# Expert-phase rework: whole-tile weight loads, a new placement of block counts, a single PSUM tag for gathers, earlier residual and norm rows, and new scratch buffers

A Trainium2 kernel in Tile, reviewed for correctness before it was run.

## The reference

~~~python
import jax, jax.numpy as jnp
from jax import lax
import numpy as np
D_MODEL = 1024
BATCH = 1
SEQ = 256
DEPTH = 1
GMLP_WIDTH = D_MODEL
GMLP_GROUPS = 4
GMLP_CHUNK = 128
N_HEADS = 8
HEAD_DIM = D_MODEL // N_HEADS
ATTN_WIDTH = N_HEADS * HEAD_DIM
MOBA_BLOCK = 256
MOBA_TOPK = 3
MOBA_QCHUNK = 16
N_EXPERTS = 32
TOP_K = 4
D_EXPERT = D_MODEL
SWIGLU_LIMIT = 7.0
SWIGLU_ALPHA = 1.702
MOE_BLOCK = 256
LN_EPS = 1e-5
DEEPNORM_ALPHA = (2 * DEPTH) ** 0.25
DEEPNORM_BETA = (8 * DEPTH) ** -0.25
IN_SPLITS = (GMLP_WIDTH, GMLP_WIDTH, ATTN_WIDTH, ATTN_WIDTH, ATTN_WIDTH, D_MODEL, D_MODEL)
IN_COLS = sum(IN_SPLITS)
kernel_name = "hybrid_gmlp_moba_moe_deepnorm"
def layer_norm(x, g, b):
    xf = x.astype(jnp.float32)
    mu = jnp.mean(xf, axis=-1, keepdims=True)
    var = jnp.mean(jnp.square(xf - mu), axis=-1, keepdims=True)
    y = (xf - mu) * lax.rsqrt(var + LN_EPS)
    return (y * g.astype(jnp.float32) + b.astype(jnp.float32)).astype(x.dtype)
def chunked_spatial_gating(u, v, w_s, b_s, ln_g, ln_b):
    B, S, _ = u.shape
    C = GMLP_CHUNK
    nc = S // C
    gd = GMLP_WIDTH // GMLP_GROUPS
    v = layer_norm(v, ln_g, ln_b).reshape(B, nc, C, GMLP_GROUPS, gd)
    causal = jnp.tril(jnp.ones((C, C), dtype=bool))
    w = jnp.where(causal[None], w_s, jnp.zeros_like(w_s))
    vs = jnp.einsum('gts,bcsgd->bctgd', w, v) + b_s.T[None, None, :, :, None]
    return u * vs.reshape(B, S, GMLP_WIDTH)
def moba_attention(q, k, v):
    B, H, S, dh = q.shape
    L = MOBA_BLOCK
    nb = -(-S // L)
    Sp = nb * L
    padw = ((0, 0), (0, 0), (0, Sp - S), (0, 0))
    q = jnp.pad(q, padw)
    k = jnp.pad(k, padw)
    v = jnp.pad(v, padw)
    kb = k.reshape(B, H, nb, L, dh)
    vb = v.reshape(B, H, nb, L, dh)
    k_mean = jnp.mean(kb.astype(jnp.float32), axis=3)
    gate = jnp.einsum('bhsd,bhnd->bhsn', q.astype(jnp.float32), k_mean)
    q_blk = jnp.arange(Sp) // L
    past = jnp.arange(nb)[None, :] < q_blk[:, None]
    gate = jnp.where(past, gate, -jnp.inf)
    topk = min(MOBA_TOPK, nb)
    _, sel = lax.top_k(gate, topk)
    sel_ok = sel < q_blk[:, None]
    scale = dh ** -0.5
    QC = MOBA_QCHUNK
    bi = jnp.arange(B)[:, None, None, None]
    hi = jnp.arange(H)[None, :, None, None]
    def query_chunk(c):
        s0 = c * QC
        qc = lax.dynamic_slice_in_dim(q, s0, QC, axis=2)
        idx = lax.dynamic_slice_in_dim(sel, s0, QC, axis=2)
        ok = lax.dynamic_slice_in_dim(sel_ok, s0, QC, axis=2)
        k_sel = kb[bi, hi, idx]
        v_sel = vb[bi, hi, idx]
        own = s0 // L
        k_own = lax.dynamic_index_in_dim(kb, own, axis=2, keepdims=False)
        v_own = lax.dynamic_index_in_dim(vb, own, axis=2, keepdims=False)
        s_sel = jnp.einsum('bhqd,bhqnld->bhqnl', qc, k_sel).astype(jnp.float32) * scale
        s_sel = jnp.where(ok[..., None], s_sel, -jnp.inf)
        s_own = jnp.einsum('bhqd,bhld->bhql', qc, k_own).astype(jnp.float32) * scale
        causal = (own * L + jnp.arange(L))[None, :] <= (s0 + jnp.arange(QC))[:, None]
        s_own = jnp.where(causal, s_own, -jnp.inf)
        s_all = jnp.concatenate([s_sel.reshape(B, H, QC, topk * L), s_own], axis=-1)
        p = jax.nn.softmax(s_all, axis=-1).astype(v.dtype)
        p_sel = p[..., :topk * L].reshape(B, H, QC, topk, L)
        p_own = p[..., topk * L:]
        return (jnp.einsum('bhqnl,bhqnld->bhqd', p_sel, v_sel)
                + jnp.einsum('bhql,bhld->bhqd', p_own, v_own))
    outs = lax.map(query_chunk, jnp.arange(Sp // QC))
    out = outs.transpose(1, 2, 0, 3, 4).reshape(B, H, Sp, dh)
    return out[:, :, :S]
def moe_ffn(h, w_router, b_router, w_up, b_up, w_down, b_down):
    B, S, D = h.shape
    x = h.reshape(-1, D)
    T = x.shape[0]
    F = D_EXPERT
    M = MOE_BLOCK
    logits = (x @ w_router).astype(jnp.float32) + b_router.astype(jnp.float32)
    top_val, top_idx = lax.top_k(logits, TOP_K)
    gate = jax.nn.softmax(top_val, axis=-1)
    A = T * TOP_K
    R = (-(-A // M)) * M + N_EXPERTS * M
    flat_e = top_idx.reshape(-1)
    flat_tok = jnp.arange(A, dtype=jnp.int32) // TOP_K
    flat_w = gate.reshape(-1)
    order = jnp.argsort(flat_e)
    e_sorted = flat_e[order]
    counts = jnp.bincount(flat_e, length=N_EXPERTS)
    padded = (counts + M - 1) // M * M
    start = jnp.cumsum(counts) - counts
    pend = jnp.cumsum(padded)
    pstart = pend - padded
    dest = pstart[e_sorted] + jnp.arange(A) - start[e_sorted]
    row_tok = jnp.zeros((R,), jnp.int32).at[dest].set(flat_tok[order])
    row_w = jnp.zeros((R,), jnp.float32).at[dest].set(flat_w[order])
    n_blocks = R // M
    block_e = jnp.minimum(jnp.searchsorted(pend, jnp.arange(n_blocks) * M, side='right'),
                          N_EXPERTS - 1)
    def expert_block(args):
        e, tok = args
        xe = x[tok]
        gu = xe @ w_up[e] + b_up[e]
        g = jnp.minimum(gu[:, :F], SWIGLU_LIMIT)
        u = jnp.clip(gu[:, F:], -SWIGLU_LIMIT, SWIGLU_LIMIT)
        act = (u + 1.0) * (g * jax.nn.sigmoid(SWIGLU_ALPHA * g))
        return act @ w_down[e] + b_down[e]
    y = lax.map(expert_block, (block_e, row_tok.reshape(n_blocks, M)))
    y = y.reshape(R, D) * row_w[:, None].astype(y.dtype)
    out = jnp.zeros_like(x).at[row_tok].add(y)
    return out.reshape(B, S, D)
def setup_inputs(seed: int = 0) -> dict:
    key = jax.random.key(seed)
    ks = jax.random.split(key, 24)
    f32 = jnp.float32
    def nrm(k, shape, scale):
        return jax.random.normal(k, shape, f32) * scale
    D, L, E, F = D_MODEL, DEPTH, N_EXPERTS, D_EXPERT
    C, G = GMLP_CHUNK, GMLP_GROUPS
    return {
        "x": nrm(ks[0], (BATCH, SEQ, D), 1.0),
        "ln_in_g": 1.0 + nrm(ks[1], (D,), 0.02),
        "ln_in_b": nrm(ks[2], (D,), 0.02),
        "w_in": nrm(ks[3], (L, D, IN_COLS), D ** -0.5),
        "gmlp_ln_g": 1.0 + nrm(ks[4], (L, GMLP_WIDTH), 0.02),
        "gmlp_ln_b": nrm(ks[5], (L, GMLP_WIDTH), 0.02),
        "w_spatial": nrm(ks[6], (L, G, C, C), C ** -0.5),
        "b_spatial": 1.0 + nrm(ks[7], (L, G, C), 0.02),
        "w_branch_a": nrm(ks[8], (L, GMLP_WIDTH, D), GMLP_WIDTH ** -0.5),
        "w_branch_b": nrm(ks[9], (L, ATTN_WIDTH, D), ATTN_WIDTH ** -0.5),
        "w_out": nrm(ks[10], (L, D, D), DEEPNORM_BETA * D ** -0.5),
        "ln_mix_g": 1.0 + nrm(ks[11], (L, D), 0.02),
        "ln_mix_b": nrm(ks[12], (L, D), 0.02),
        "w_router": nrm(ks[13], (L, D, E), D ** -0.5),
        "b_router": nrm(ks[14], (L, E), 0.01),
        "w_up": nrm(ks[15], (L, E, D, 2 * F), D ** -0.5),
        "b_up": nrm(ks[16], (L, E, 2 * F), 0.01),
        "w_down": nrm(ks[17], (L, E, F, D), DEEPNORM_BETA * F ** -0.5),
        "b_down": nrm(ks[18], (L, E, D), 0.01),
        "ln_ffn_g": 1.0 + nrm(ks[19], (L, D), 0.02),
        "ln_ffn_b": nrm(ks[20], (L, D), 0.02),
    }
def reference(x, ln_in_g, ln_in_b, w_in, gmlp_ln_g, gmlp_ln_b, w_spatial, b_spatial,
              w_branch_a, w_branch_b, w_out, ln_mix_g, ln_mix_b, w_router, b_router,
              w_up, b_up, w_down, b_down, ln_ffn_g, ln_ffn_b):
    B, S, D = x.shape
    offsets = list(np.cumsum(IN_SPLITS)[:-1])
    h = layer_norm(x, ln_in_g, ln_in_b)
    for l in range(DEPTH):
        p = h @ w_in[l]
        u_a, v_a, q, k, v, g_a, g_b = jnp.split(p, offsets, axis=-1)
        y_a = chunked_spatial_gating(jax.nn.gelu(u_a, approximate=False),
                                     jax.nn.gelu(v_a, approximate=False),
                                     w_spatial[l], b_spatial[l], gmlp_ln_g[l], gmlp_ln_b[l])
        def heads(t):
            return t.reshape(B, S, N_HEADS, HEAD_DIM).transpose(0, 2, 1, 3)
        y_b = moba_attention(heads(q), heads(k), heads(v))
        y_b = y_b.transpose(0, 2, 1, 3).reshape(B, S, ATTN_WIDTH)
        merged = (jax.nn.sigmoid(g_a) * (y_a @ w_branch_a[l])
                  + jax.nn.sigmoid(g_b) * (y_b @ w_branch_b[l]))
        h = layer_norm(DEEPNORM_ALPHA * h + merged @ w_out[l], ln_mix_g[l], ln_mix_b[l])
        f = moe_ffn(h, w_router[l], b_router[l], w_up[l], b_up[l], w_down[l], b_down[l])
        h = layer_norm(DEEPNORM_ALPHA * h + f, ln_ffn_g[l], ln_ffn_b[l])
    return h
_drawn_inputs = setup_inputs
def setup_inputs(seed=0):
    import zlib
    import numpy as np
    out = dict(_drawn_inputs(seed))
    spreads = {}
    factors = {'gmlp_ln_g': 74.075,
     'gmlp_ln_b': 79.767,
     'b_spatial': 58.538,
     'b_router': 3.477,
     'b_up': 8.0,
     'b_down': 8.0,
     'ln_ffn_g': 23.04,
     'ln_ffn_b': 23.807}
    for name, (base, spread) in spreads.items():
        noise = np.random.default_rng([zlib.crc32(name.encode()), seed]).standard_normal(out[name].shape)
        drawn = base * np.exp(spread * noise) if base else spread * noise
        out[name] = __import__('jax').numpy.asarray(drawn.astype(out[name].dtype))
    for name, factor in factors.items():
        out[name] = (out[name] * factor).astype(out[name].dtype)
    return out
~~~

## The kernel before

This version passed the check below.

Parts that the change does not touch are left out, as marked.

~~~python
from contextlib import ExitStack
import concourse.bass as bass
import concourse.tile as tile
from concourse import mybir
from concourse._compat import with_exitstack
FT = mybir.dt.float32
FR = mybir.dt.float32r
BF = mybir.dt.bfloat16
I32 = mybir.dt.int32
U32 = mybir.dt.uint32
AF = mybir.ActivationFunctionType
OP = mybir.AluOpType
AX = mybir.AxisListType
PSUM = bass.MemoryType.PSUM
P = 128
D = 1024
T = 2
NC = 8
H = 8
HD = 128
G = 4
NE = 32
TOPK = 4
CAP = 32
LATE = 30
W1, W2, W3 = 3, 6, 4
POOL_U = (0, 1, 3)
MS = {mybir.EngineType.PE}
STARTS = {mybir.EngineType.PE, mybir.EngineType.DVE, mybir.EngineType.Activation}
TRIPLE = (8, 10, 12)
BLOCKS = [2, 2] + [3 if p in TRIPLE else 2 - p % 2 for p in range(2, NE)]
N2, N3 = 15, 3
GRP = 8
NOV = 32
NB = NE + NOV
EPS = 1e-5
LIMIT = 7.0
SW_ALPHA = 1.702
ALPHA = 2.0 ** 0.25
@with_exitstack
def tile_kernel(ctx: ExitStack, tc: tile.TileContext, x, ln_in_g, ln_in_b, w_in, gmlp_ln_g, gmlp_ln_b,
# ... lines 42 to 44 left out
    keep = ctx.enter_context(tc.tile_pool(name="keep", bufs=1))
    ringp = ctx.enter_context(tc.tile_pool(name="ring", bufs=1))
    small = ctx.enter_context(tc.tile_pool(name="small", bufs=2))
    s1 = ExitStack()
    bank = {"pool": s1.enter_context(tc.tile_pool(name="psum1", bufs=1, space=PSUM)), "mm": 4, "tp": 2, "at": 2}
    def ps_mm():
        return bank["pool"].tile([P, 512], FT, name="mm", bufs=bank["mm"])
    def ps_tp():
        return bank["pool"].tile([P, 512], FT, name="tp", bufs=bank["tp"])
    def ps_at():
        return bank["pool"].tile([P, 512], FT, name="at", bufs=bank["at"])
    def bcast(src, n):
        return bass.AP(tensor=src.tensor, offset=src.offset, ap=[[0, P], [1, n]])
    x_t = x[0].rearrange("(t p) d -> p t d", p=P)
    out_t = out[0].rearrange("(t p) d -> p t d", p=P)
    R = [ringp.tile([P, 8192], FT, name=f"R{i}") for i in range(4)]
    xn = keep.tile([P, T, D], FT, name="xn")
    acc = keep.tile([P, T, D], FT, name="acc")
    for t in range(T):
        nc.sync.dma_start(xn[:, t], x_t[:, t])
    ident = keep.tile([P, P], FT, name="ident")
    nc.vector.memset(ident, 1.0)
    nc.gpsimd.affine_select(ident, ident, pattern=[[-1, P]], compare_op=OP.is_equal, fill=0.0, base=0,
                            channel_multiplier=1)
    mhalf = keep.tile([P, 1], FT, name="mhalf")
    nc.vector.memset(mhalf, -0.5)
    lnrow = keep.tile([2 * NC, P], FT, name="lnrow")
    nc.scalar.dma_start(lnrow[:NC], ln_in_g.rearrange("(c p) -> c p", p=P))
    nc.scalar.dma_start(lnrow[NC:], ln_in_b.rearrange("(c p) -> c p", p=P))
    lm = keep.tile([P, 2, NC], FT, name="lm")
    wr = keep.tile([P, NC, NE], FT, name="wr")
    rb = keep.tile([P, NE], FT, name="rb")
    bup_h = keep.tile([P, 512], FR, name="bup_h")
    bup_l = keep.tile([P, 512], FR, name="bup_l")
    def sub(r, lo, shape):
        n = shape[0] * shape[1] if len(shape) == 2 else shape[0]
        v = R[r][:, lo:lo + n]
# ... lines 82 to 106 left out
    mats = [wi[:, 1024:2048], wi[:, 0:1024], wi[:, 2048:3072], wi[:, 3072:4096], wi[:, 4096:5120],
            wi[:, 5120:6144], w_branch_a[0], wi[:, 6144:7168], w_branch_b[0], w_out[0]]
    names = ["va", "ua", "q", "k", "v", "ga", "A", "gb", "B", "O"]
    n_pieces = 2 * len(mats)
    def load_piece(i):
        src = mats[i // 2][:, (i % 2) * 512:(i % 2) * 512 + 512].rearrange("(c p) n -> p c n", p=P)
        dst = piece_v[i % 3]
        if i == 0:
            for j in range(4):
                nc.sync.dma_start(dst[:, 2 * j:2 * j + 2], src[:, 2 * j:2 * j + 2])
        else:
            nc.sync.dma_start(dst, src)
    wu = w_up[0].rearrange("e (p c) n -> e p (c n)", c=NC)
    wd = w_down[0].rearrange("e (h p c) n -> e p h (c n)", h=2, c=NC // 2)
    steps = []
    for p in range(NE):
        before_it = [("d", p - 1)] if p and p < NE - 1 else []
        steps += before_it + [("a", p)] if BLOCKS[p] > 2 else [("a", p)] + before_it
        steps.append(("b", p))
    steps += [("d", NE - 2), ("d", NE - 1)]
    order = [(p, k + h) for k, p in steps for h in "01"]
    i = order.index((2, "a0"))
    order[i:i + 4] = order[i + 2:i + 4] + order[i:i + 2]
    ring = {}
    expert_at = {0: 0, 1: 1}
    dyn = {}
    def half(slot):
        return R[slot // 2][:, slot % 2 * 4096:slot % 2 * 4096 + 4096]
    def load_next(slot):
        if len(ring) == len(order):
            return
        p, k = order[len(ring)]
        ring[p, k] = slot
        if p not in expert_at:
            expert_at[p] = nc.values_load(dyn["ids"][0:1, p:p + 1], engines=[mybir.EngineType.SP], min_val=0,
                                          max_val=NE - 1)
        e, h = expert_at[p], int(k[1])
        if k[0] == "d":
            src = wd[e][:, h] if isinstance(e, int) else wd[bass.ds(e, 1)].rearrange("o p h n -> (o p) h n")[:, h]
        else:
            src = wu[e] if isinstance(e, int) else wu[bass.ds(e, 1)].rearrange("o p n -> (o p) n")
            lo = 8192 * (k[0] == "b") + 4096 * h
            src = src[:, lo:lo + 4096]
        cuts = 4 if len(ring) == len(order) else 1
        w = 4096 // cuts
        for j in range(cuts):
            nc.sync.dma_start(half(slot)[:, j * w:(j + 1) * w], src[:, j * w:(j + 1) * w])
    for i in range(3):
        load_piece(i)
    sp1 = s1.enter_context(tc.tile_pool(name="s1", bufs=1))
    nc.sync.dma_start(ws_raw, w_spatial[0].rearrange("g t s -> t g s"))
    nc.sync.dma_start(bs_raw, b_spatial[0])
    nc.sync.dma_start(gmlp_gb[:, 0], bcast(gmlp_ln_g, D))
    nc.sync.dma_start(gmlp_gb[:, 1], bcast(gmlp_ln_b, D))
    nc.sync.dma_start(lnin_gb[:, 0], bcast(ln_in_g, D))
    nc.sync.dma_start(lnin_gb[:, 1], bcast(ln_in_b, D))
    nc.sync.dma_start(lm[:, 0], ln_mix_g[0].rearrange("(p c) -> p c", c=NC))
    nc.sync.dma_start(lm[:, 1], ln_mix_b[0].rearrange("(p c) -> p c", c=NC))
    nc.sync.dma_start(wr, w_router[0].rearrange("(p c) e -> p c e", c=NC))
    nc.sync.dma_start(rb, bcast(b_router[0], NE))
    nc.sync.dma_start(bup, b_up[0].rearrange("e (n f) -> (e n) f", f=512))
    mask1 = sp1.tile([P, 256], FT, name="mask1")
    nc.gpsimd.memset(mask1, 0.0)
    nc.gpsimd.affine_select(mask1, mask1, pattern=[[-1, 256]], compare_op=OP.is_ge, fill=-3.0e38, base=128,
                            channel_multiplier=1)
    hTh = sp1.tile([P, NC, 256], FR, name="hTh")
    hTl = sp1.tile([P, NC, 256], FR, name="hTl")
    yTh = sp1.tile([P, NC, 256], FR, name="yTh")
    yTl = sp1.tile([P, NC, 256], FR, name="yTl")
    def ln_stats(src):
        st = small.tile([P, 2, 6], FT, name="st")
        for j in range(2):
            nc.vector.bn_stats(st[:, j], src[:, j * 512:(j + 1) * 512])
        mv = small.tile([P, 4], FT, name="mv")
        nc.vector.bn_aggr(mv[:, 0:2], st)
        nc.vector.tensor_scalar(mv[:, 2:3], mv[:, 1:2], EPS, None, op0=OP.add)
        nc.gpsimd.tensor_tensor(mv[:, 3:4], mv[:, 2:3], mhalf, op=OP.pow)
        def finish(dst):
            nc.vector.tensor_scalar(dst, src, mv[:, 0:1], mv[:, 3:4], op0=OP.subtract, op1=OP.mult)
        return finish
    def ln_norm(src, dst):
        ln_stats(src)(dst)
    def split_psum(ps, hi, lo):
        nc.scalar.activation(hi, ps, AF.Copy)
        nc.vector.tensor_tensor(lo, ps, hi.bitcast(FT), op=OP.subtract)
    lnc = sp1.tile([P, 2, NC], FT, name="lnc")
# ... lines 193 to 209 left out
    bsT = sp1.tile([P, G], FT, name="bsT")
    def constants():
        iota = dict(allow_small_or_imprecise_dtypes=True)
        k = {}
        k["iota_e"] = keep.tile([P, NE], FT, name="iota_e")
        nc.gpsimd.iota(k["iota_e"], pattern=[[1, NE]], base=0, channel_multiplier=0, **iota)
        k["iota_s"] = keep.tile([P, 3 * CAP], FT, name="iota_s")
        nc.gpsimd.iota(k["iota_s"], pattern=[[1, 3 * CAP]], base=1, channel_multiplier=0, **iota)
        k["ones"] = keep.tile([P, P], BF, name="ones")
        nc.vector.memset(k["ones"], 1.0)
        k["before"] = keep.tile([P, P], BF, name="before")
        nc.gpsimd.affine_select(k["before"], k["ones"], pattern=[[1, P]], compare_op=OP.is_gt, fill=0.0, base=0,
                                channel_multiplier=-1)
        k["iota_p"] = keep.tile([P, 1], FT, name="iota_p")
        nc.gpsimd.iota(k["iota_p"], pattern=[[0, 1]], base=0, channel_multiplier=1, **iota)
        k["rows"] = keep.tile([P, P], FT, name="rows_of")
        nc.gpsimd.iota(k["rows"].rearrange("p (n s) -> p n s", n=4), pattern=[[-1, 4], [0, CAP]], base=0,
                       channel_multiplier=1, **iota)
        k["onesf"] = keep.tile([2 * NE, P], FT, name="onesf")
        nc.vector.memset(k["onesf"], 1.0)
        k["rev_e"] = keep.tile([NE, NE], FT, name="rev_e")
        nc.gpsimd.iota(k["rev_e"], pattern=[[-1, NE]], base=NE - 1, channel_multiplier=0, **iota)
        k["rev_p"] = keep.tile([NE, 1], FT, name="rev_p")
        nc.gpsimd.iota(k["rev_p"], pattern=[[0, 1]], base=NE - 1, channel_multiplier=-1, **iota)
        k["ranked"] = keep.tile([NE, 1], FT, name="ranked")
        nc.vector.tensor_scalar(k["ranked"], k["iota_p"][:NE], 1.5, None, op0=OP.is_gt)
        k["fixed"] = keep.tile([NE, 1], FT, name="fixed")
        nc.vector.tensor_scalar(k["fixed"], k["iota_p"][:NE], 100.0, None, op0=OP.add)
        nc.vector.scalar_tensor_tensor(k["fixed"], k["iota_p"][:NE], 1.5, k["fixed"], op0=OP.is_lt, op1=OP.mult)
        k["code_of"] = keep.tile([NE, NE], FT, name="code_of")
        nc.gpsimd.iota(k["code_of"][:, 0:2], pattern=[[1, 2]], base=100, channel_multiplier=0, **iota)
        pairs = k["code_of"][:, 2:].rearrange("p (i s) -> p s i", s=2)
        nc.gpsimd.iota(pairs[:, 1], pattern=[[1, N2]], base=N2, channel_multiplier=0, **iota)
        first = (TRIPLE[0] - 2) // 2
        nc.gpsimd.iota(pairs[:, 0, :first], pattern=[[1, first]], base=N2 - first, channel_multiplier=0, **iota)
        nc.gpsimd.iota(pairs[:, 0, first:], pattern=[[1, N2 - first]], base=0, channel_multiplier=0, **iota)
        k["slots"] = keep.tile([NE, 8], FT, name="slots")
        nc.gpsimd.iota(k["slots"], pattern=[[CAP, 8]], base=0, channel_multiplier=0, **iota)
        k["number"] = keep.tile([NE, NOV], FT, name="number")
        nc.gpsimd.iota(k["number"], pattern=[[1, NOV]], base=0, channel_multiplier=0, **iota)
        return k
    def router_prep():
        ps = ps_at()
        for c in range(NC):
            nc.tensor.matmul(ps[:, :NE], lm[:, 1, c:c + 1].to_broadcast([P, P]), wr[:, c], start=c == 0, stop=c == NC - 1)
        nc.vector.tensor_tensor(rb, ps[:, :NE], rb, op=OP.add)
        wrg = wr
        nc.vector.tensor_tensor(wrg, wr, lm[:, 0, :, None].to_broadcast([P, NC, NE]), op=OP.mult)
        return wrg
    def split_bias():
        nc.scalar.activation(bup_h, bup, AF.Copy)
        nc.gpsimd.tensor_tensor(bup_l, bup, bup_h.bitcast(FT), op=OP.subtract)
    def spatial_prep():
        ps = ps_tp()
        for g in range(G):
            nc.tensor.transpose(ps[:, g * P:(g + 1) * P], ws_raw[:, g], ident)
        nc.scalar.activation(wsT, ps.rearrange("p (g s) -> p g s", g=G), AF.Copy)
        ps = ps_tp()
        nc.tensor.transpose(ps[:, :G], bs_raw, ident[:G, :G])
        nc.vector.tensor_copy(bsT, ps[:, :G])
    def to_T(src, dh, dl, halves=(0, 1)):
        for hf in halves:
            for t in range(T):
                ps = ps_tp()
                for i in range(4):
                    c = 4 * hf + i
# ... lines 276 to 283 left out
    def spatial():
# ... lines 285 to 296 left out
        to_T(ua, yTh, yTl)
    def qk_T(src, dst, hf):
        for j in range(2):
            ps = ps_tp()
# ... lines 301 to 307 left out
    nmax = sp1.tile([P, 2, H], FT, name="nmax")
    ssum = sp1.tile([P, 2, H], FT, name="ssum")
    srec = sp1.tile([P, 2, H], FT, name="srec")
    SCALE = HD ** -0.5
# ... lines 312 to 360 left out
    def split(u):
# ... lines 362 to 365 left out
        hi = sp1.tile([P, 2, 512], FR, name="whi", bufs=3)
        lo = sp1.tile([P, 2, 512], FR, name="wlo", bufs=3)
# ... lines 368 to 397 left out
    LOOK = 2
    def product(i, first=None):
        a_h, a_l = {"A": (yTh, yTl), "B": (yTh, yTl)}.get(names[i // 2], (hTh, hTl))
        ps = [ps_mm(), ps_mm()]
# ... lines 402 to 430 left out
    for i in range(n_pieces):
# ... lines 432 to 435 left out
        if i == n_pieces - 2:
            z_st = [small.tile([P, 2, 6], FT, name="st") for _ in range(T)]
# ... lines 438 to 472 left out
    mvs = [small.tile([P, 4], FT, name="mv") for _ in range(T)]
# ... lines 474 to 476 left out
    evac(n_pieces - 1, ps, [0])
    nc.vector.bn_stats(z_st[0][:, 1], acc[:, 0, 512:])
    evac(n_pieces - 1, ps, [1])
    nc.vector.bn_aggr(mvs[0][:, 0:2], z_st[0])
    nc.vector.bn_stats(z_st[1][:, 1], acc[:, 1, 512:])
    z_scale(0)
    nc.vector.bn_aggr(mvs[1][:, 0:2], z_st[1])
    z_scale(1)
    s1.close()
    bank.update(pool=ctx.enter_context(tc.tile_pool(name="psum2", bufs=1, space=PSUM, reuse_waits="tile")), mm=2, tp=1,
                at=1)
    def ps_ac():
        return bank["pool"].tile([P, 1024], FT, name="ac", bufs=2)
    sp2 = ctx.enter_context(tc.tile_pool(name="s2", bufs=1, reuse_waits="tile"))
    xT = [sp2.tile([P, NC, GRP * CAP], FT, name=f"xT{i}") for i in range(2)]
    hT2 = xT[1]
    g_bc = sp2.tile([P, D], FT, name="g_bc")
    nc.sync.dma_start(g_bc, bcast(ln_mix_g[0], D))
    low, up = 0, 64
    tables = sp2.tile([P, D + T * P], FT, name="tables")
    gT = tables[:NE + 1, :T * P].rearrange("p (t q) -> p t q", t=T)
    rkT = tables[:NE, T * P:2 * T * P].rearrange("p (t q) -> p t q", t=T)
    bd = tables[up:up + NE + 1, :D]
    gD = tables[up:up + NE + 1, D:].rearrange("p (t q) -> p t q", t=T)
    gates = sp2.tile([P, T, NE + 1], FT, name="gates")
    nc.gpsimd.memset(gates[:, :, NE], ALPHA)
    iota_s, iota_p = const["iota_s"], const["iota_p"]
    def one_hot(dst, n, rank):
        nc.vector.tensor_scalar(dst, iota_s[:, :n], rank, None, op0=OP.is_equal)
    def gather(pt, dst, w, js=range(4)):
        for j in js:
            ps = (ps_tp if j % 2 else ps_at)()
            for i in range(2):
                c = 2 * j + i
                for t in range(T):
                    nc.tensor.matmul(ps[:, i * w:(i + 1) * w], zn[:, t, c * P:(c + 1) * P], pt[:, t, :w],
                                     start=t == 0, stop=t == T - 1)
            for i in range(2):
                c = 2 * j + i
                if i:
                    nc.vector.tensor_scalar(dst[:, c, :w], ps[:, i * w:(i + 1) * w], lm[:, 0, c:c + 1],
                                            lm[:, 1, c:c + 1], op0=OP.mult, op1=OP.add)
                else:
                    nc.scalar.activation(dst[:, c, :w], ps[:, i * w:(i + 1) * w], AF.Identity,
                                         scale=lm[:, 0, c:c + 1], bias=lm[:, 1, c:c + 1])
    def weighted(rank, gate, k):
        ptg = sp2.tile([P, T, P], FT, name="ptg", bufs=4)
        for t in range(T):
            nc.vector.tensor_scalar(ptg[:, t].rearrange("p (n s) -> p n s", n=4),
                                    iota_s[:, None, k * CAP:(k + 1) * CAP].to_broadcast([P, 4, CAP]), rank(t), gate(t),
                                    op0=OP.is_equal, op1=OP.mult)
        return ptg
    def spread(ptg):
        ps = ps_tp()
        for t in range(T):
            nc.tensor.transpose(ps[:, t * P:(t + 1) * P], ptg[:, t], ident)
        qt = sp2.tile([P, T, P], FT, name="qt", bufs=4)
        nc.vector.tensor_copy(qt, ps[:, :T * P].rearrange("p (t q) -> p t q", t=T))
        return qt
    def bias_rows(e4):
        at = sp2.tile([P, P], FR, name="rows", bufs=3)
        nc.vector.tensor_scalar(at, const["rows"], e4, None, op0=OP.is_equal)
        return at
    def up_bias(ps, at):
# ... lines 541 to 546 left out
    def swiglu(ps):
        act = sp2.tile([2 * CAP, 512], FT, name="act", bufs=4)
        gg = sp2.tile([2 * CAP, 512], FT, name="gg", bufs=2)
        sg = sp2.tile([2 * CAP, 512], FT, name="sg", bufs=2)
# ... lines 551 to 556 left out
    def act_T(act):
# ... lines 558 to 561 left out
        at = sp2.tile([P, 4, 2, CAP], FT, name="actT", bufs=4)
        nc.vector.tensor_copy(at, ps[:, :8 * CAP].rearrange("p (c h s) -> p c h s", c=4, h=2))
        return at
    def down_half(py, at, w, h, tick=None):
        for c in range(4):
            for n in range(4):
# ... lines 568 to 572 left out
    def y_of(py):
        y = sp2.tile([P, 256], FT, name="y", bufs=3)
        nc.scalar.activation(y, py[:, :256], AF.Copy)
        return y
    def scatter(y, qt, to, start, stop):
        for t in range(T):
            for n in range(4):
# ... lines 580 to 582 left out
    tab = sp2.tile([P, 2 * T + 1, NB], FT, name="tab")
    ids = sp2.tile([P, NB], I32, name="ids")
    left = sp2.tile([P, 1], I32, name="left")
    e4 = sp2.tile([P, NE], FT, name="e4")
    fours = sp2.tile([P, 2], FT, name="fours")
    nc.gpsimd.iota(fours, pattern=[[4, 2]], base=0, channel_multiplier=0, allow_small_or_imprecise_dtypes=True)
    dyn["ids"] = ids
    cm = sp2.tile([NE, 16], FT, name="cm")
    keys = sp2.tile([NE, NE], FT, name="keys")
    perm = sp2.tile([NE, NB], FT, name="perm")
    shift = sp2.tile([NE, NB], FT, name="shift")
    nc.vector.memset(shift[:, :NE], 0.0)
    def place_counts():
# ... lines 596 to 616 left out
        nb = sp2.tile([NE, 1], BF, name="nb")
        nc.vector.tensor_copy(nb, nl)
        return nb
    def place_left(nb):
        ps = ps_at()
        nc.tensor.matmul(ps[:NE, 0:1], before[:NE, :NE], nb, start=True, stop=True)
# ... lines 623 to 630 left out
        nc.vector.scalar_tensor_tensor(at, lo, -float(CAP), cap, op0=OP.mult, op1=OP.add)
        nc.vector.tensor_scalar(sh, num, float(CAP), at, op0=OP.mult, op1=OP.add)
        nc.vector.scalar_tensor_tensor(sh, sh, -1.0, pl, op0=OP.mult, op1=OP.mult)
    def turn_tables():
        ps = ps_tp()
        for t in range(T):
            nc.tensor.transpose(ps[:NE + 1, t * P:(t + 1) * P], gates[:, t], ident)
            nc.tensor.transpose(ps[:NE, (T + t) * P:(T + t + 1) * P], rk[:, t], ident)
        pd = ps_at()
        for t in range(T):
            nc.tensor.matmul(pd[up:up + NE + 1, t * P:(t + 1) * P], gates[:, t], ident, start=True, stop=True)
        nc.scalar.activation(gD, pd[up:up + NE + 1, :T * P].rearrange("p (t q) -> p t q", t=T), AF.Copy)
        nc.scalar.activation(gT, ps[:NE + 1, :T * P].rearrange("p (t q) -> p t q", t=T), AF.Copy)
        nc.scalar.activation(rkT, ps[:NE, T * P:2 * T * P].rearrange("p (t q) -> p t q", t=T), AF.Copy)
    def place_table():
        ps = ps_at()
        for t in range(T):
            nc.tensor.matmul(ps[:, t * NB:(t + 1) * NB], rkT[:, t], perm, start=True, stop=False)
            nc.tensor.matmul(ps[:, t * NB:(t + 1) * NB], const["onesf"][:NE], shift, start=False, stop=True)
            nc.tensor.matmul(ps[:, (T + t) * NB:(T + t + 1) * NB], gT[:NE, t], perm, start=True, stop=True)
        nc.tensor.matmul(ps[:, 2 * T * NB:(2 * T + 1) * NB], iota_p[:NE].to_broadcast([NE, P]), perm, start=True,
                         stop=True)
        nc.vector.tensor_copy(tab, ps[:, :(2 * T + 1) * NB].rearrange("p (a b) -> p a b", b=NB))
        nc.vector.tensor_copy(ids, tab[:, 2 * T])
        nc.vector.tensor_scalar(e4, tab[:, 2 * T, :NE], 4.0, None, op0=OP.mult)
    def residual():
        nc.scalar.activation(g_bc, g_bc, AF.Copy, scale=ALPHA)
        for t in range(T):
            nc.gpsimd.tensor_tensor(acc[:, t].rearrange("p (q c) -> p q c", c=NC),
                                    zn[:, t].rearrange("p (c q) -> p q c", c=NC),
                                    g_bc.rearrange("p (q c) -> p q c", c=NC), op=OP.mult)
    def add_residual(t):
        for n in range(4):
            to = yacc[n // 2][:, n % 2, t * 256:(t + 1) * 256]
            nc.tensor.matmul(to, gD[:, t], bd[:, n * 256:(n + 1) * 256], start=False, stop=False)
            nc.tensor.matmul(to, ident, acc[:, t, n * 256:(n + 1) * 256], start=False, stop=False)
    def last_norm():
        for a in range(2):
            for j in range(2):
                ps = ps_tp()
                nc.tensor.matmul(ps, const["onesf"][32 * a:32 * a + 1], g_bc[32 * a:32 * a + 1, j * 512:(j + 1) * 512], start=True, stop=True)
                nc.scalar.activation(gb[:, a, j * 512:(j + 1) * 512], ps, AF.Copy)
    groups = [[0, 1], [2]]
    for p in range(3, NE):
        if len(groups) == 2 or sum(BLOCKS[q] for q in groups[-1]) + BLOCKS[p] > GRP:
            groups.append([])
        groups[-1].append(p)
    group_of = {p: g for g, ps in enumerate(groups) for p in ps}
    at_col = {p: CAP * sum(BLOCKS[q] for q in ps if q < p) for ps in groups for p in ps}
    width = [CAP * sum(BLOCKS[q] for q in ps) for ps in groups]
    pts = {}
    def col(p, t, what):
        if p < 2:
            return (rk, gates)[what][:, t, p:p + 1]
        return tab[:, what * T + t, p:p + 1]
    def masks(g):
        pts[g] = sp2.tile([P, T, GRP * CAP], FT, name="pt", bufs=2)
        for p in groups[g]:
            for t in range(T):
                n = BLOCKS[p] * CAP
                one_hot(pts[g][:, t, at_col[p]:at_col[p] + n], n, col(p, t, 0))
    def gather_group(g, js=range(4)):
        if g not in pts:
            masks(g)
        gather(pts[g], xT[g % 2], width[g], js)
    clock = [0]
    pend = []
    def tick(summing=False):
        clock[0] += 1
        if pend and pend[0][0] <= clock[0] and not (summing and pend[0][2]):
            pend.pop(0)[1]()
    def later(wait, f, bank=False):
        pend.append((clock[0] + wait, f, bank))
    ups, acts, actTs, qts = {}, {}, {}, {}
    def xs_of(u):
        p, k = u
        o = at_col[p] + k * CAP
        return xT[group_of[p] % 2][:, :, o:o + CAP]
    rows = {}
    def start_up(u, other=False):
        p = u[0]
        if p not in rows:
            rows[p] = bias_rows((fours if p < 2 else e4)[:, p:p + 1])
        ups[u] = (ps_at if other else ps_mm)()
        up_bias(ups[u], rows[p])
    def up_part(us, i):
        w = half(ring[us[0][0], ("a0", "a1", "b0", "b1")[i]])
        for u in us:
            for c in (2 * i, 2 * i + 1):
                up_quad(ups[u], w, xs_of(u), c)
                tick(BLOCKS[u[0]] > 2)
    def turn(u):
        actTs[u] = act_T(acts.pop(u))
    def end_up(u):
        acts[u] = swiglu(ups.pop(u))
        later(5, lambda: turn(u))
    LAST = (NE - 1, BLOCKS[NE - 1] - 1)
    def weigh(u):
        p, k = u
        qts[u] = spread(weighted(lambda t: col(p, t, 0), lambda t: col(p, t, 1), k))
    def step(kind, p, free):
        blocks = [(p, k) for k in range(BLOCKS[p])]
        if kind == "a":
            for u in blocks:
                if u not in ups:
                    start_up(u, u[1] == 2)
            for i in range(2):
                up_part(blocks, i)
                free(p, ("a0", "a1")[i])
        elif kind == "b":
            up_part(blocks, 2)
            free(p, "b0")
            for u in blocks:
                up_part([u], 3)
                end_up(u)
            free(p, "b1")
            for u in blocks:
                later(1, lambda u=u: weigh(u))
        else:
            for u in blocks:
                while u not in qts or u not in actTs:
                    pend.pop(0)[1]()
            for u in blocks:
                py = ps_at()
                for h in range(2):
                    down_half(py, actTs[u], half(ring[p, f"d{h}"]), h, lambda: tick(True))
                    if u == blocks[-1]:
                        free(p, f"d{h}")
                y = y_of(py)
                later(2, lambda u=u, y=y: scatter(y, qts.pop(u), yacc, u == (0, 0), False))
    maskb = sp2.tile([P, T, NE], BF, name="maskb")
    rk = sp2.tile([P, T, NE], FT, name="rk")
    zn = xn
    def warm(n, ps):
        for _ in range(n):
            nc.tensor.matmul(ps.rearrange("p (a q) -> p a q", a=4), ones, ones[:, None, :].to_broadcast([P, 4, P]),
                             start=True, stop=True)
    def turn_z(t, wide):
        halves = [(ps_at if t else ps_tp)(), wide[:, t * 512:(t + 1) * 512]]
        for j in range(2):
            for i in range(4):
                c = 4 * j + i
                nc.tensor.transpose(halves[j][:, i * P:(i + 1) * P], zn[:, t, c * P:(c + 1) * P], ident)
            dst = hT2[:, 4 * j:4 * j + 4, t * P:(t + 1) * P]
            src = halves[j].rearrange("p (c q) -> p c q", c=4)
            if j and t:
                nc.vector.tensor_copy(dst, src)
            else:
                nc.scalar.activation(dst, src, AF.Copy)
    def pick(t, ps):
        for c in range(NC):
            nc.tensor.matmul(ps[:, :NE], hT2[:, c, t * P:(t + 1) * P], wrg[:, c], start=c == 0, stop=c == NC - 1)
        lg = sp2.tile([P, NE], FT, name="lg", bufs=2)
        nc.vector.tensor_tensor(lg, ps[:, :NE], rb, op=OP.add)
        v8 = sp2.tile([P, 8], FT, name="v8", bufs=2)
        nc.vector.max(v8, lg)
        i8 = sp2.tile([P, 8], U32, name="i8", bufs=2)
        nc.vector.max_index(i8, v8, lg)
        i4 = sp2.tile([P, TOPK], FT, name="i4", bufs=2)
        nc.vector.tensor_copy(i4, i8[:, :TOPK])
        eq = sp2.tile([P, NE, TOPK], FT, name="eq", bufs=1)
# ... lines 792 to 811 left out
    for t in range(T):
        ps = picks[t][0][:, NE:2 * NE]
        nc.tensor.matmul(ps, before, maskb[:, t], start=True, stop=t == 0)
        if t:
            nc.tensor.matmul(ps, ones, maskb[:, 0], start=False, stop=True)
        nc.vector.scalar_tensor_tensor(rk[:, t], ps, 1.0, maskb[:, t], op0=OP.add, op1=OP.mult)
    warm(W3, idle)
    gather_group(0, range(2))
    for t in range(T):
        _, lg, v8 = picks[t]
        nv = sp2.tile([P, 4], FT, name="nv", bufs=2)
        nc.vector.tensor_scalar(nv[:, 0:1], v8[:, 0:1], -1.0, None, op0=OP.mult)
        ex = sp2.tile([P, NE], FT, name="ex", bufs=1)
# ... lines 825 to 828 left out
    start_up((0, 1))
    first = [(0, 0), (0, 1)]
    up_part(first[:1], 0)
    nb = place_counts()
    up_part(first[1:], 0)
    for u in first:
        up_part([u], 1)
    gather_group(0, range(2, 4))
    chain.close()
    residual()
    yacc = [ps_ac().rearrange("p (n q) -> p n q", n=2) for _ in range(2)]
    gb = xT[len(groups) % 2].rearrange("p c q -> p (c q)").rearrange("p (a d) -> p a d", a=2)
    j_of = {g: list(range(4)) if g else [] for g in range(len(groups))}
    with tc.manual_schedule(engines=MS):
        def free(p, k):
            load_next(ring[p, k])
        def fetch(g):
            if g < len(groups):
                masks(g)
                for j in range(4):
                    later(1, lambda: gather_group(g, [j_of[g].pop(0)]), True)
        free(0, "a0")
        free(0, "a1")
        nc.sync.dma_start(g_bc[0:1], ln_ffn_g)
        nc.sync.dma_start(g_bc[32:33], ln_ffn_b)
        later(1, lambda: place_left(nb), True)
        later(2, turn_tables, True)
        later(6, place_table, True)
        for kind, p in steps[1:-1]:
            while kind == "a" and j_of[group_of[p]]:
                pend.pop(0)[1]()
            step(kind, p, free)
            if kind == "b":
                if p == 0:
                    while place_table in [f for _, f, _ in pend]:
                        pend.pop(0)[1]()
                    fetch(1)
                g = group_of[p]
                if p == groups[g][-1]:
                    fetch(g + 2)
                if p == LATE:
                    for t in range(T):
                        later(1, lambda t=t: add_residual(t))
                if p == groups[-2][-1]:
                    later(1, last_norm)
        while pend:
            pend.pop(0)[1]()
    f_st = sp2.tile([P, T, 4, 6], FT, name="f_st")
    f_mv = sp2.tile([P, T, 4], FT, name="f_mv")
    def half_stats(t, j):
        for n in range(2):
            nc.vector.bn_stats(f_st[:, t, 2 * j + n], yacc[j][:, n, t * 256:(t + 1) * 256])
    def row_stats(t):
        m = f_mv[:, t]
# ... lines 883 to 890 left out
    with tc.manual_schedule(engines=STARTS):
        py = ps_at()
        for h in range(2):
            down_half(py, actTs[LAST], half(ring[LAST[0], f"d{h}"]), h)
        scatter(y_of(py), qts.pop(LAST), yacc, False, True)
        stats()
    n_left = nc.values_load(left[0:1, 0:1], min_val=0, max_val=NOV)
    with tc.For_i(0, n_left) as i:
        cur = sp2.tile([P, 2 * T + 1, 1], FT, name="cur")
        nc.vector.tensor_copy(cur, tab[:, :, bass.ds(i + NE, 1)])
        idx = sp2.tile([P, 1], I32, name="idx")
        nc.vector.tensor_copy(idx, cur[:, 2 * T])
        e = nc.values_load(idx[0:1, 0:1], engines=[mybir.EngineType.SP], min_val=0, max_val=NE - 1)
        up_e = wu[bass.ds(e, 1)].rearrange("o p n -> (o p) n")
        nc.sync.dma_start(R[0], up_e[:, 0:8192])
        nc.sync.dma_start(R[1], up_e[:, 8192:16384])
        nc.sync.dma_start(R[2].rearrange("p (h n) -> p h n", h=2), wd[bass.ds(e, 1)].rearrange("o p h n -> (o p) h n"))
        four = sp2.tile([P, 1], FT, name="four")
        nc.vector.tensor_scalar(four, cur[:, 2 * T], 4.0, None, op0=OP.mult)
        pt = sp2.tile([P, T, CAP], FT, name="ptl")
        for t in range(T):
            one_hot(pt[:, t], CAP, cur[:, t])
        xs = xT[(len(groups) - 1) % 2][:, :, :CAP]
        gather(pt, xs, CAP)
        ps = ps_mm()
        up_bias(ps, bias_rows(four))
        for c in range(NC):
            up_quad(ps, half(c // 2), xs, c)
        at = act_T(swiglu(ps))
        qt = spread(weighted(lambda t: cur[:, t], lambda t: cur[:, T + t], 0))
        py = ps_at()
        for h in range(2):
            down_half(py, at, half(4 + h), h)
        y = y_of(py)
        for j in range(2):
            to = [ps_mm(), ps_mm()]
            for i in range(2):
                s = slice((2 * j + i) * CAP, (2 * j + i + 1) * CAP)
                for t in range(T):
                    nc.tensor.matmul(to[i][:, t * 256:(t + 1) * 256], qt[s, t], y[s], start=True, stop=True)
            for i in range(2):
                nc.vector.tensor_copy(acc[:, 0, :512], to[i])
                nc.vector.tensor_tensor(yacc[j][:, i], yacc[j][:, i], acc[:, 0, :512], op=OP.add)
        stats()
    with tc.manual_schedule(engines={mybir.EngineType.DVE, mybir.EngineType.Activation}):
        for t in range(T):
            for j in range(2):
                m = f_mv[:, t]
                cols = slice(j * 512, (j + 1) * 512)
                a = acc[:, t, cols]
                nc.vector.scalar_tensor_tensor(a.rearrange("p (n q) -> p n q", n=2),
                                               yacc[j][:, :, t * 256:(t + 1) * 256], m[:, 0:1],
                                               gb[:, 0, cols].rearrange("p (n q) -> p n q", n=2), op0=OP.subtract,
                                               op1=OP.mult)
                nc.vector.scalar_tensor_tensor(a, a, m[:, 3:4], gb[:, 1, cols], op0=OP.mult, op1=OP.add)
                nc.sync.dma_start(out_t[:, t, cols], a)
_INS = ['x', 'ln_in_g', 'ln_in_b', 'w_in', 'gmlp_ln_g', 'gmlp_ln_b', 'w_spatial', 'b_spatial', 'w_branch_a',
        'w_branch_b', 'w_out', 'ln_mix_g', 'ln_mix_b', 'w_router', 'b_router', 'w_up', 'b_up', 'w_down', 'b_down',
        'ln_ffn_g', 'ln_ffn_b']
_OUTS = [((1, 256, 1024), 'float32')]
def kernel(**inputs):
# ... lines 952 to 955 left out
    from concourse.bass_utils import run_bass_kernel_spmd as _run
    nc = _bacc.Bacc("TRN2", target_bir_lowering=False, num_devices=1, dynamic_dma_scratch_size=1024)
    arrays, args = {}, []
    for name in _INS:
        a = _np.ascontiguousarray(inputs[name])
        arrays[f"in_{name}_dram"] = a
        args.append(nc.dram_tensor(f"in_{name}_dram", a.shape, _mybir.dt.from_np(a.dtype), kind="ExternalInput").ap())
    for i, (shape, dtype) in enumerate(_OUTS):
        dt = _mybir.dt.from_np(_np.dtype(dtype))
        args.append(nc.dram_tensor(f"out_{i}_dram", shape, dt, kind="ExternalOutput").ap())
    with _tile.TileContext(nc) as tc:
        tile_kernel(tc, *args)
    r = _run(nc, [arrays], core_ids=[0])
    got = tuple(r.results[0][f"out_{i}_dram"] for i in range(len(_OUTS)))
    return got[0]
~~~

## The change

The expert loop should stream weights with fewer, larger DMAs, so positions 4 to 29 fill a whole 8192-column ring tile once both of its halves are free. The one-, two- and three-block positions are rearranged, and the position codes come from a checked table built in Python. Token gathers move to the `tp` PSUM tag, so they no longer have to avoid steps that hold the `at` bank. The residual and final-norm rows are issued in small pieces in mid-stream, with the norm rows in `acc` and the output staged in a spent weight slot.

~~~diff
--- before.py
+++ after.py
@@ -21,16 +21,23 @@
 G = 4
 NE = 32
 TOPK = 4
 CAP = 32
-LATE = 30
+WHOLE = range(4, 30)
+RESIDUAL_AT, NORM_AT = 6, 16
 W1, W2, W3 = 3, 6, 4
 POOL_U = (0, 1, 3)
 MS = {mybir.EngineType.PE}
 STARTS = {mybir.EngineType.PE, mybir.EngineType.DVE, mybir.EngineType.Activation}
-TRIPLE = (8, 10, 12)
-BLOCKS = [2, 2] + [3 if p in TRIPLE else 2 - p % 2 for p in range(2, NE)]
+SINGLE = (2, 3) + tuple(range(5, 24, 2)) + (27, 29, 31)
+TRIPLE = (8, 14, 20)
 N2, N3 = 15, 3
+BLOCKS = [1 if p in SINGLE else 3 if p in TRIPLE else 2 for p in range(NE)]
+CODES = [100, 101] + [0] * (NE - 2)
+for blocks, lo in ((3, 0), (2, N3), (1, N2)):
+    for i, p in enumerate([p for p in range(2, NE) if BLOCKS[p] == blocks]):
+        CODES[p] = lo + i
+assert sorted(CODES[2:]) == list(range(NE - 2))
 GRP = 8
 NOV = 32
 NB = NE + NOV
 EPS = 1e-5
@@ -131,27 +138,45 @@
     expert_at = {0: 0, 1: 1}
     dyn = {}
     def half(slot):
         return R[slot // 2][:, slot % 2 * 4096:slot % 2 * 4096 + 4096]
+    done = []
     def load_next(slot):
+        done.append(slot)
         if len(ring) == len(order):
             return
         p, k = order[len(ring)]
-        ring[p, k] = slot
+        n = 2 if p in WHOLE else 1
+        if len(done) < n:
+            return
+        slots = done[-n:]
+        done.clear()
+        for i, to in enumerate(slots):
+            ring[p, k[0] + str(int(k[1]) + i)] = to
         if p not in expert_at:
             expert_at[p] = nc.values_load(dyn["ids"][0:1, p:p + 1], engines=[mybir.EngineType.SP], min_val=0,
                                           max_val=NE - 1)
         e, h = expert_at[p], int(k[1])
+        if n == 2:
+            assert h == 0 and slots[0] % 2 == 0 and slots[1] == slots[0] + 1
+            to = R[slots[0] // 2]
+        else:
+            to = half(slot)
         if k[0] == "d":
-            src = wd[e][:, h] if isinstance(e, int) else wd[bass.ds(e, 1)].rearrange("o p h n -> (o p) h n")[:, h]
+            src = wd[e] if isinstance(e, int) else wd[bass.ds(e, 1)].rearrange("o p h n -> (o p) h n")
+            if n == 2:
+                to = to.rearrange("p (h n) -> p h n", h=2)
+            else:
+                src = src[:, h]
         else:
             src = wu[e] if isinstance(e, int) else wu[bass.ds(e, 1)].rearrange("o p n -> (o p) n")
             lo = 8192 * (k[0] == "b") + 4096 * h
-            src = src[:, lo:lo + 4096]
-        cuts = 4 if len(ring) == len(order) else 1
-        w = 4096 // cuts
-        for j in range(cuts):
-            nc.sync.dma_start(half(slot)[:, j * w:(j + 1) * w], src[:, j * w:(j + 1) * w])
+            src = src[:, lo:lo + 4096 * n]
+        if len(ring) == len(order):
+            for j in range(4):
+                nc.sync.dma_start(to[:, j * 1024:(j + 1) * 1024], src[:, j * 1024:(j + 1) * 1024])
+        else:
+            nc.sync.dma_start(to, src)
     for i in range(3):
         load_piece(i)
     sp1 = s1.enter_context(tc.tile_pool(name="s1", bufs=1))
     nc.sync.dma_start(ws_raw, w_spatial[0].rearrange("g t s -> t g s"))
@@ -236,14 +261,10 @@
         k["fixed"] = keep.tile([NE, 1], FT, name="fixed")
         nc.vector.tensor_scalar(k["fixed"], k["iota_p"][:NE], 100.0, None, op0=OP.add)
         nc.vector.scalar_tensor_tensor(k["fixed"], k["iota_p"][:NE], 1.5, k["fixed"], op0=OP.is_lt, op1=OP.mult)
         k["code_of"] = keep.tile([NE, NE], FT, name="code_of")
-        nc.gpsimd.iota(k["code_of"][:, 0:2], pattern=[[1, 2]], base=100, channel_multiplier=0, **iota)
-        pairs = k["code_of"][:, 2:].rearrange("p (i s) -> p s i", s=2)
-        nc.gpsimd.iota(pairs[:, 1], pattern=[[1, N2]], base=N2, channel_multiplier=0, **iota)
-        first = (TRIPLE[0] - 2) // 2
-        nc.gpsimd.iota(pairs[:, 0, :first], pattern=[[1, first]], base=N2 - first, channel_multiplier=0, **iota)
-        nc.gpsimd.iota(pairs[:, 0, first:], pattern=[[1, N2 - first]], base=0, channel_multiplier=0, **iota)
+        for p in range(NE):
+            nc.gpsimd.memset(k["code_of"][:, p:p + 1], float(CODES[p]))
         k["slots"] = keep.tile([NE, 8], FT, name="slots")
         nc.gpsimd.iota(k["slots"], pattern=[[CAP, 8]], base=0, channel_multiplier=0, **iota)
         k["number"] = keep.tile([NE, NOV], FT, name="number")
         nc.gpsimd.iota(k["number"], pattern=[[1, NOV]], base=0, channel_multiplier=0, **iota)
@@ -502,11 +523,11 @@
     nc.gpsimd.memset(gates[:, :, NE], ALPHA)
     iota_s, iota_p = const["iota_s"], const["iota_p"]
     def one_hot(dst, n, rank):
         nc.vector.tensor_scalar(dst, iota_s[:, :n], rank, None, op0=OP.is_equal)
-    def gather(pt, dst, w, js=range(4)):
+    def gather(pt, dst, w, js=range(4), turns=False):
         for j in js:
-            ps = (ps_tp if j % 2 else ps_at)()
+            ps = (ps_at if turns and j % 2 == 0 else ps_tp)()
             for i in range(2):
                 c = 2 * j + i
                 for t in range(T):
                     nc.tensor.matmul(ps[:, i * w:(i + 1) * w], zn[:, t, c * P:(c + 1) * P], pt[:, t, :w],
@@ -658,19 +679,18 @@
         for t in range(T):
             nc.gpsimd.tensor_tensor(acc[:, t].rearrange("p (q c) -> p q c", c=NC),
                                     zn[:, t].rearrange("p (c q) -> p q c", c=NC),
                                     g_bc.rearrange("p (q c) -> p q c", c=NC), op=OP.mult)
-    def add_residual(t):
-        for n in range(4):
-            to = yacc[n // 2][:, n % 2, t * 256:(t + 1) * 256]
-            nc.tensor.matmul(to, gD[:, t], bd[:, n * 256:(n + 1) * 256], start=False, stop=False)
-            nc.tensor.matmul(to, ident, acc[:, t, n * 256:(n + 1) * 256], start=False, stop=False)
-    def last_norm():
-        for a in range(2):
-            for j in range(2):
-                ps = ps_tp()
-                nc.tensor.matmul(ps, const["onesf"][32 * a:32 * a + 1], g_bc[32 * a:32 * a + 1, j * 512:(j + 1) * 512], start=True, stop=True)
-                nc.scalar.activation(gb[:, a, j * 512:(j + 1) * 512], ps, AF.Copy)
+    def add_residual(t, n):
+        to = yacc[n // 2][:, n % 2, t * 256:(t + 1) * 256]
+        nc.tensor.matmul(to, gD[:, t], bd[:, n * 256:(n + 1) * 256], start=False, stop=False)
+        nc.tensor.matmul(to, ident, acc[:, t, n * 256:(n + 1) * 256], start=False, stop=False)
+    gb = acc
+    def last_norm(a, j):
+        ps = ps_tp()
+        nc.tensor.matmul(ps, const["onesf"][32 * a:32 * a + 1], g_bc[32 * a:32 * a + 1, j * 512:(j + 1) * 512],
+                         start=True, stop=True)
+        nc.scalar.activation(gb[:, a, j * 512:(j + 1) * 512], ps, AF.Copy)
     groups = [[0, 1], [2]]
     for p in range(3, NE):
         if len(groups) == 2 or sum(BLOCKS[q] for q in groups[-1]) + BLOCKS[p] > GRP:
             groups.append([])
@@ -691,17 +711,17 @@
                 one_hot(pts[g][:, t, at_col[p]:at_col[p] + n], n, col(p, t, 0))
     def gather_group(g, js=range(4)):
         if g not in pts:
             masks(g)
-        gather(pts[g], xT[g % 2], width[g], js)
+        gather(pts[g], xT[g % 2], width[g], js, g == 0)
     clock = [0]
     pend = []
-    def tick(summing=False):
+    def tick():
         clock[0] += 1
-        if pend and pend[0][0] <= clock[0] and not (summing and pend[0][2]):
+        if pend and pend[0][0] <= clock[0]:
             pend.pop(0)[1]()
-    def later(wait, f, bank=False):
-        pend.append((clock[0] + wait, f, bank))
+    def later(wait, f):
+        pend.append((clock[0] + wait, f))
     ups, acts, actTs, qts = {}, {}, {}, {}
     def xs_of(u):
         p, k = u
         o = at_col[p] + k * CAP
@@ -717,9 +737,9 @@
         w = half(ring[us[0][0], ("a0", "a1", "b0", "b1")[i]])
         for u in us:
             for c in (2 * i, 2 * i + 1):
                 up_quad(ups[u], w, xs_of(u), c)
-                tick(BLOCKS[u[0]] > 2)
+                tick()
     def turn(u):
         actTs[u] = act_T(acts.pop(u))
     def end_up(u):
         acts[u] = swiglu(ups.pop(u))
@@ -752,9 +772,9 @@
                     pend.pop(0)[1]()
             for u in blocks:
                 py = ps_at()
                 for h in range(2):
-                    down_half(py, actTs[u], half(ring[p, f"d{h}"]), h, lambda: tick(True))
+                    down_half(py, actTs[u], half(ring[p, f"d{h}"]), h, tick)
                     if u == blocks[-1]:
                         free(p, f"d{h}")
                 y = y_of(py)
                 later(2, lambda u=u, y=y: scatter(y, qts.pop(u), yacc, u == (0, 0), False))
@@ -836,42 +856,44 @@
     gather_group(0, range(2, 4))
     chain.close()
     residual()
     yacc = [ps_ac().rearrange("p (n q) -> p n q", n=2) for _ in range(2)]
-    gb = xT[len(groups) % 2].rearrange("p c q -> p (c q)").rearrange("p (a d) -> p a d", a=2)
     j_of = {g: list(range(4)) if g else [] for g in range(len(groups))}
     with tc.manual_schedule(engines=MS):
         def free(p, k):
             load_next(ring[p, k])
         def fetch(g):
             if g < len(groups):
                 masks(g)
                 for j in range(4):
-                    later(1, lambda: gather_group(g, [j_of[g].pop(0)]), True)
+                    later(1, lambda: gather_group(g, [j_of[g].pop(0)]))
         free(0, "a0")
         free(0, "a1")
         nc.sync.dma_start(g_bc[0:1], ln_ffn_g)
         nc.sync.dma_start(g_bc[32:33], ln_ffn_b)
-        later(1, lambda: place_left(nb), True)
-        later(2, turn_tables, True)
-        later(6, place_table, True)
+        later(1, lambda: place_left(nb))
+        later(2, turn_tables)
+        later(6, place_table)
         for kind, p in steps[1:-1]:
             while kind == "a" and j_of[group_of[p]]:
                 pend.pop(0)[1]()
             step(kind, p, free)
             if kind == "b":
                 if p == 0:
-                    while place_table in [f for _, f, _ in pend]:
+                    while place_table in [f for _, f in pend]:
                         pend.pop(0)[1]()
                     fetch(1)
                 g = group_of[p]
                 if p == groups[g][-1]:
                     fetch(g + 2)
-                if p == LATE:
+                if p == RESIDUAL_AT:
                     for t in range(T):
-                        later(1, lambda t=t: add_residual(t))
-                if p == groups[-2][-1]:
-                    later(1, last_norm)
+                        for n in range(4):
+                            later(1, lambda t=t, n=n: add_residual(t, n))
+                if p == NORM_AT:
+                    for a in range(2):
+                        for j in range(2):
+                            later(1, lambda a=a, j=j: last_norm(a, j))
         while pend:
             pend.pop(0)[1]()
     f_st = sp2.tile([P, T, 4, 6], FT, name="f_st")
     f_mv = sp2.tile([P, T, 4], FT, name="f_mv")
@@ -928,17 +950,18 @@
                 s = slice((2 * j + i) * CAP, (2 * j + i + 1) * CAP)
                 for t in range(T):
                     nc.tensor.matmul(to[i][:, t * 256:(t + 1) * 256], qt[s, t], y[s], start=True, stop=True)
             for i in range(2):
-                nc.vector.tensor_copy(acc[:, 0, :512], to[i])
-                nc.vector.tensor_tensor(yacc[j][:, i], yacc[j][:, i], acc[:, 0, :512], op=OP.add)
+                nc.vector.tensor_copy(R[3][:, :512], to[i])
+                nc.vector.tensor_tensor(yacc[j][:, i], yacc[j][:, i], R[3][:, :512], op=OP.add)
         stats()
+    res = half(ring[NE - 1, "a0"]).rearrange("p (t d) -> p t d", t=4)
     with tc.manual_schedule(engines={mybir.EngineType.DVE, mybir.EngineType.Activation}):
         for t in range(T):
             for j in range(2):
                 m = f_mv[:, t]
                 cols = slice(j * 512, (j + 1) * 512)
-                a = acc[:, t, cols]
+                a = res[:, t, cols]
                 nc.vector.scalar_tensor_tensor(a.rearrange("p (n q) -> p n q", n=2),
                                                yacc[j][:, :, t * 256:(t + 1) * 256], m[:, 0:1],
                                                gb[:, 0, cols].rearrange("p (n q) -> p n q", n=2), op0=OP.subtract,
                                                op1=OP.mult)
~~~

## The check

The check is the build for the chip, then a run in the instruction-level simulator with its race detector on. The run must end, and the outputs must be finite and agree with the reference within bounds. The ways it can end:

A. it passes
B. a data race: two accesses to the same memory (SBUF, PSUM or DRAM) that nothing orders, a PSUM bank conflict among them
C. a semaphore race: a wait that different increments can meet, or an increment or clear that is not ordered with a wait and can change what the wait sees
D. deadlock or hang: instructions wait on each other for ever, whether the build finds the cycle, the simulator stops, or the run times out
E. NaN or inf turns up in an output or on the way
F. wrong values: finite, but they differ from the reference by more than the check allows
G. a read of memory that was never written or still holds another tile's data, or an access out of bounds
H. the build refuses the kernel: no space, an operand or instruction that the hardware rules do not allow, or a check of the builder such as low-precision accumulation
I. the chip stops the program with an error

## The review, before the run

**Weight ring (least trusted).** A whole load needs `slots[0] % 2 == 0 and slots[1] == slots[0] + 1`.
- Frees come in adjacent pairs, always `x0` then `x1`, and loads come in pairs too.
- Call the initial pairs P0=(0,a), P1=(0,b), P2=(1,a), P3=(0,d). The frees then give 1b→P0, 1d→P1, 2a→P2, 2b→P3, 3a→P0, 2d→P2, 3b→P1, 4a→P3.
- The first whole item, (4,a0), is index 22. It matches free number 14, the start of a pair, so parity holds.
- At the far end a30 is single, d29 whole and b30 single. `done.clear()` after each load keeps the pairing.
- All four initial pairs must be aligned. The first eight `load_next` calls lie in omitted, untouched lines. If they are misaligned, the assert stops the build. That is the one point the shown code does not close.

**Load contents.**
- For `a` and `b`, `src[:, lo:lo + 4096 * n]` with h = 0 gives 0:8192 or 8192:16384 of a 16384-wide row.
- For `d`, both sides are [128, 2, 4096], the form the overflow loop already uses.
- Pair j, in load order, is loaded at the pair of frees number j-4 and before its own use, so `ring` has no missing key.
- The last item (31,d1) is not whole, so its four cuts of 1024 cover a half slot.

**Codes.** There are 3 triples, 12 doubles from position 2 on, and 15 singles. The codes are 0–2, 3–14 and 15–29, which match `N3` and `N2`. Capacity by rank is unchanged. The 32 memsets cover every column of `code_of`.

**Groups.** They are [0,1], [2], [3–7], [8–11], [12–15], [16–19], [20–23], [24–27], [28–31], at most 7 blocks each. Two gather columns of 224 use 448 of 512 fp32. Each `xT` half is rewritten only by `fetch(g + 2)`, after the last up product of group g. The overflow loop uses `xT[0]`, which the last group has finished with.

**PSUM.** Banks are mm 2 + tp 1 + at 1 + ac 4 = 8.
- Dropping the `summing` guard is safe only if nothing popped during `down_half` or a triple takes `ps_at`.
- In-loop gathers now take `ps_tp`. `spread` and `last_norm` also do, and `turn` was never guarded before.
- `place_left`, `turn_tables` and `place_table` do use `ps_at`. They pop during or right after `b` of position 0, which has two blocks in `ps_mm`, and `while place_table in [f for _, f in pend]` drains them before the first down step.

**Slot deadlock from a longer queue.** Eight `add_residual` and four `last_norm` closures now sit in `pend`.
- Each down step first pops until its `qts` and `actTs` exist. By FIFO order every earlier scatter has then been issued.
- Live `y` is at most 3 of 3. Live `qt`, `act` and `actT` are at most 3 of 4, also at the tail where b31 precedes d30. PE never waits on a release that comes later in its own order.

**`acc` reuse.** `residual` writes it, `add_residual` (queued after b6) reads it, and `last_norm` (queued after b16) overwrites it. FIFO order plus Tile's write-after-read tracking orders them. `yacc` was started by scatter (0,0) well before b6, so `start=False` accumulates. `gD` comes from `turn_tables`, already drained.

**Scratch.** The overflow loop loads R[0], R[1] and R[2] and reads halves 0 to 5, so `R[3][:, :512]` is free once the last down product is done. The final eight items a31, b31, d30 and d31 are never replaced, so `ring[NE - 1, "a0"]` is a spent slot. Viewing it with `t=4` fits 4096 columns, and it is written before its output DMA.

**Numerics.** Only the fp32 accumulation order and the block positions change. No new SBUF is allocated.

Chances: A 87%, B 2%, C 1%, D 3%, E 0.5%, F 2%, G 1%, H 3%, I 0.5%.

Forecast: A

## The result

The version passed the check. It also gave the right result on a Trainium2 chip.

## Which parts matter

Each of these was run through the same check:

- the change without its part at lines 139 to 153 (from `ring[p, k] = slot`) of the kernel before: passed the check
- the change without its part at lines 695 to 756 (from `gather(pts[g], xT[g % 2], width[g], js)`) of the kernel before: was refused by the build ("ValueError: too many values to unpack (expected 2) /   line 990, in kernel: tile_kernel(tc, *args) /   line 882, in tile_kernel: while place_table in [f for _, f in pend]:")

## Why

The check passed, so the question is which lines keep each risky place safe. The orderings below are read from the code. The slips named with them were not run.

**Paired loads into the ring.** A whole load writes both halves of one `R` tile, so both halves must have been read earlier in the code. `if len(done) < n: return` holds the DMA back until two slots are free. Issued at the first free, the DMA would stand in code before the second half's products, and those would read a later item's weights.

The pairing holds by count. (4, "a0") is item 22. After the eight initial loads it is reached on the fifteenth free, the first half of step b of position 2. The assert on `slots` checks adjacency and an even start while the kernel is built, and the build finished, so every pair was aligned.

The run without lines 139 to 153 also passed. Loads of one half slot at a time therefore pass too, and the pairing is not needed for the right result.

**The `at` bank during down products.** There is one `at` bank. In a down step `py = ps_at()` holds it until `y_of(py)` reads it, after all of `down_half`. Work popped by `tick` inside `down_half` comes earlier in PE order than the remaining products.

If such work asked for `ps_at`, its matmul would wait for `py`. The release of `py` needs products that stand behind that matmul on PE, so PE would stop. The old `summing` flag prevented this.

The new code prevents it by tag: `gather` takes `ps_at` only with `turns`, which `gather_group` passes as `g == 0`, and group 0 is gathered before the loop. `spread` and `last_norm` take `ps_tp`. The tag that `act_T` takes stands in lines left out, but the old flag did not hold `turn` back either. The three placement functions are popped during step b of position 0 or drained right after it by `while place_table in [f for _, f in pend]`, before the first down step. A triple also keeps its third block in `at` through its `a` and `b`, and the `d` step of the position before it comes ahead of its `a`.

**`acc` as norm rows.** `add_residual` reads `acc`, then `last_norm` writes it through `gb = acc`. They are queued after positions 6 and 16, and `pend` is first in, first out, so the reads come first in code and Tile orders the write after them. With the two positions swapped, the residual matmul would have added the gain and bias rows.

The two other users of `acc` were moved as well: the overflow scratch to `R[3]`, which the overflow loop does not load, and the output to `res`. Had the output stayed in `acc`, the rows for t = 0 would have overwritten the gains that t = 1 reads.

**Codes and widths.** Three triples, twelve doubles and fifteen singles match `N3` and `N2`, and the assert on `CODES` confirms a permutation. No group exceeds seven blocks, so two gather columns take at most 448 of the bank's 512 fp32.

**What the evidence does not settle.** The run without lines 695 to 756 was refused with "too many values to unpack (expected 2)". The old three-part queue entries no longer match the loop that unpacks two. That says nothing about whether the guard could be dropped. No run put a `ps_at` gather inside a down step, and none shows whether the overflow loop made any trip.

## On a chip

The version gave the right result on a Trainium2 chip as well. The Trainium skill's PSUM page says ScalarE and VectorE reads of one bank and quadrant at the same time collide on hardware, and `gather` drains one bank with both engines, so the kernel depends on the ordering Tile generates there. Nothing shown tells whether inputs that make the overflow loop run were tried on the chip.

## The review in hindsight

The forecast was right. The deciding step was to ask, under "PSUM", which popped closures still take `ps_at` once the `summing` guard is gone, and to find that, in the code shown, only the three placement functions do and that they are drained before any down step. Working through the `y` and `qt` buffers with the longer queue dealt with another deadlock route.

The alignment of the eight initial slots was rightly named as an open point. The finished build closes it through the assert.

One statement is too narrow: "Each `xT` half is rewritten only by `fetch(g + 2)`". `xT[1]` is also `hT2` and is first overwritten by `fetch(1)`. It is safe because `pick` reads `hT2` earlier in the code, but the review did not say so.

## What to carry to other kernels

When a scheduling guard around a single PSUM bank is removed, list every deferred function that can run while the bank is held and check which tag each one takes. When a buffer gets a second life, find all its other users: here the scratch, the output staging and the norm rows all had to be settled together. A run with a part left out that fails on a mismatched tuple shows only that the edits belong together, not that the removed guard was unnecessary.
